# A change to a kernel

A Trainium2 kernel in raw Bass for eight cores. Each change is traced through the code before it is run; then its result is given, and at the end why.

## The inputs

From the reference program:

~~~python
D_MODEL = 1024
BATCH = 8
SEQ = 2048
DEPTH = 1
PLE_DIM = 256
D_FF = 2816
CONV_CH = 512
CONV_K = 3
SSM_WIDTH = 512
SSM_GROUP = 16
SSM_GROUPS = SSM_WIDTH // SSM_GROUP
SSM_STATE = 64
ALPHA = (2.0 * DEPTH) ** 0.25
BETA = (8.0 * DEPTH) ** -0.25
LN_EPS = 1e-5
IN_COLS = 3 * CONV_CH + SSM_WIDTH + 2 * D_MODEL
def setup_inputs(seed: int = 0) -> dict:
    key = jax.random.key(seed)
    ks = jax.random.split(key, 40)
    f32 = jnp.float32
    nrm = lambda k, shape, s: (jax.random.normal(k, shape, f32) * s)
    L = DEPTH
    def gain(k):
        return 1.0 + nrm(k, (L, D_MODEL), 0.01)
    def bias(k, n=D_MODEL):
        return nrm(k, (L, n), 0.01)
    n_idx = jnp.arange(SSM_STATE, dtype=f32)
    lam_re = -0.5 + nrm(ks[20], (L, SSM_GROUPS, SSM_STATE), 0.01)
    lam_im = math.pi * n_idx[None, None, :] + nrm(ks[21], (L, SSM_GROUPS, SSM_STATE), 0.01)
    log_step = jax.random.uniform(ks[22], (L, SSM_GROUPS), f32,
                                  math.log(0.001), math.log(0.1))
    return {
        "x": jax.random.normal(ks[0], (BATCH, SEQ, D_MODEL), f32),
        "p": jax.random.normal(ks[1], (DEPTH, BATCH, SEQ, PLE_DIM), f32),
        "ffn1_w_in": nrm(ks[2], (L, D_MODEL, 2 * D_FF), D_MODEL ** -0.5),
        "ffn1_w_out": nrm(ks[3], (L, D_FF, D_MODEL), BETA * D_FF ** -0.5),
        "ln1_g": gain(ks[4]),
        "ln1_b": bias(ks[5]),
        "mix_w_in": nrm(ks[6], (L, D_MODEL, IN_COLS), D_MODEL ** -0.5),
        "conv_w": nrm(ks[7], (L, CONV_K, CONV_CH), CONV_K ** -0.5),
        "conv_b": bias(ks[8], CONV_CH),
        "conv_w_out": nrm(ks[9], (L, CONV_CH, D_MODEL), BETA * CONV_CH ** -0.5),
        "ssm_lam_re": lam_re,
        "ssm_lam_im": lam_im,
        "ssm_log_step": log_step,
        "ssm_b_re": nrm(ks[23], (L, SSM_GROUPS, SSM_STATE, SSM_GROUP), (2.0 * SSM_GROUP) ** -0.5),
        "ssm_b_im": nrm(ks[24], (L, SSM_GROUPS, SSM_STATE, SSM_GROUP), (2.0 * SSM_GROUP) ** -0.5),
        "ssm_c_re": nrm(ks[25], (L, SSM_GROUPS, SSM_GROUP, SSM_STATE), (2.0 * SSM_STATE) ** -0.5),
        "ssm_c_im": nrm(ks[26], (L, SSM_GROUPS, SSM_GROUP, SSM_STATE), (2.0 * SSM_STATE) ** -0.5),
        "ssm_d": nrm(ks[27], (L, SSM_GROUPS, SSM_GROUP), 1.0),
        "ssm_w_glu": nrm(ks[28], (L, SSM_WIDTH, 2 * D_MODEL), BETA * SSM_WIDTH ** -0.5),
        "mix_w_out": nrm(ks[29], (L, D_MODEL, D_MODEL), BETA * D_MODEL ** -0.5),
        "ln2_g": gain(ks[10]),
        "ln2_b": bias(ks[11]),
        "ffn2_w_in": nrm(ks[12], (L, D_MODEL, 2 * D_FF), D_MODEL ** -0.5),
        "ffn2_w_out": nrm(ks[13], (L, D_FF, D_MODEL), BETA * D_FF ** -0.5),
        "ln3_g": gain(ks[14]),
        "ln3_b": bias(ks[15]),
        "ple_w_in": nrm(ks[16], (L, PLE_DIM, D_MODEL), BETA * PLE_DIM ** -0.5),
        "ple_w_gate": nrm(ks[17], (L, D_MODEL, D_MODEL), D_MODEL ** -0.5),
        "ln4_g": gain(ks[18]),
        "ln4_b": bias(ks[19]),
    }
~~~

## The kernel

This version passes the check below. Parts that the changes do not touch are left out, as marked.

~~~python
import math
from contextlib import ExitStack
import numpy as np
import concourse.bass as bass
import concourse.mybir as mybir
from concourse.bass_utils import run_bass_kernel_spmd
F32 = mybir.dt.float32
BF16 = mybir.dt.bfloat16
U8 = mybir.dt.uint8
AF = mybir.ActivationFunctionType
ALU = mybir.AluOpType
D = 1024
SEQ = 2048
DFF = 2816
NF = DFF // 128
NJ = NF // 2
PLE = 256
ALPHA = 2.0 ** 0.25
EPS = 1e-5
NCORES = 8
PT_AFTER = (32, 33, 34, 35)
CAST_AFTER = (33, 34, 35)
TP_AFTER = (37, 39, 41, 42)
PRE = 4
ROT_BEHIND = (1, 4, 6, 7)
CAST_BEHIND = {0: 3, 1: 4, 2: 5, 4: 6, 5: 7}
MERGE = [(ft, th) for ft in (2, 3, 0, 1, 4, 5, 6, 7) for th in range(2)]
MERGE_N = {u: i for i, u in enumerate(MERGE)}
WCH = [(0, 6), (6, 12), (12, 17), (17, 22)]
KB = 1024
def chunk_of(k):
    return [i for i, (a, b) in enumerate(WCH) if a <= k < b][0]
def mixer_order():
    def cc(ct):
        return [("cc", ct, th) for th in range(2)]
    def cb(ct):
        return [("cb", ct, th) for th in range(2)]
    def gx(ft):
        return [("gx", ft, th) for th in range(2)]
    def gc(ft):
        return [("gc", ft, th) for th in range(2)]
    def su(a, b):
        return [("su", s) for s in range(a, b)]
    def half(th):
        return [("cc", 0, th), ("cc", 1, th)]
# ... lines 46 to 50 left out
    for ft, th in MERGE:
        out += [("gs", ft, th), ("ga", ft, th)]
    return out
CCN = {k[1:]: i for i, k in enumerate([k for k in mixer_order() if k[0] == "cc"])}
def units(m, st):
    n = 4 + st
    return [(f, th) for th in range(2) for f in range(n)] + [(f, th) for f in range(n, NF) for th in range(2)]
UNITS = {(m, st): units(m, st) for m in range(2) for st in range(2)}
UN = {(m, st) + u: i for m, st in UNITS for i, u in enumerate(UNITS[m, st])}
def psum_order():
    out = []
    def unit(m, st, i):
        out.append(("f", m, st) + UNITS[m, st][i])
        if m == 0 and st == 0 and i in PT_AFTER:
            out.append(("pt", PT_AFTER.index(i)))
        if m == 0 and st == 0 and i in TP_AFTER:
            out.append(("tp", TP_AFTER.index(i)))
# ... lines 68 to 87 left out
        for s in range(8):
            out.append(("o", m, 1, s))
            if s > 0:
                out.append(("t", m, 3, s - 1))
            for e in embed_at.get(s, ()):
                out += [("pg", m, e), ("pe", m, e)]
        out[-1:] = [("t", m, 3, 7), ("pe", m, 6), ("pg", m, 7), ("pe", m, 7)]
    return out
PSN = {k: i for i, k in enumerate(psum_order())}
ONE_BANK = ("su", "cb", "ut", "st", "gx", "ga", "t")
def banks_of_uses():
    out, last, seen, b = {}, {}, [0] * 8, 0
    for k in psum_order():
        n = 1 if k[0] in ONE_BANK or k[0] == "gc" and k[2] < PRE else 2
        if b + n > 8:
            b = 0
        out[k] = (b, seen[b], [p for p in {last[i]: 0 for i in range(b, b + n) if i in last}])
        seen[b] += 1
        last.update((i, k) for i in range(b, b + n))
        b = (b + n) % 8
    return out
BANKS = banks_of_uses()
def weight_order():
    out = []
    for m in range(2):
        a, b, c = ((0, 1, 2), (1, 0, 2))[m]
        if m == 0:
            out += [(("f", 0, 0, j), j % 3) for j in range(NJ)]
        else:
            out += [(("f", 1, 0, j), (0, 3, 2, 1)[j] if j < 4 else (0, 2, 1)[(j - 4) % 3]) for j in range(NJ)]
        out += [(("cc", m, 0), c), (("su", m), a), (("cb", m), b), (("cc", m, 1), c)]
        out += [(("gc", m, 0), a), (("gc", m, 1), c), (("gc", m, 2), b), (("gc", m, 3), a)]
        out += [(("gs", m, 1), b), (("gs", m, 0), a), (("gs", m, 2), c), (("gs", m, 3), b)]
        out += [(("f", m, 1, j), (a, b, c)[j % 3]) for j in range(NJ)]
        out += [(("pg", m, 0), c), (("pg", m, 1), b)]
    return out
WSLOT = dict(weight_order())
WKEYS = [k for k, _ in weight_order()]
WN = {k: [j for j in WKEYS if WSLOT[j] == WSLOT[k]].index(k) for k in WKEYS}
FWN = {k: [j for j in WKEYS if WSLOT[j] == WSLOT[k] and j[0] == "f"].index(k) for k in WKEYS if k[0] == "f"}
def last_use_of_weights(key):
    if key[0] == "f":
        return ("f", key[1], key[2], 2 * key[3] + 1, 1)
    if key[0] == "cc":
        return ("cc", key[1], 2 * key[2] + 1, 1)
    if key[0] == "su":
        return ("su", key[1], 7)
    if key[0] == "cb":
        return ("cb", key[1], 3, 1)
    if key[0] == "gc":
        return ("gc", key[1], 2 * key[2] + 1, 1)
    if key[0] == "gs":
        return ("ga", key[1], 2 * key[2] + 1, 1)
    return ("pg", key[1], 7)
LN_SEQ = [{"o": (k[1], 2 * k[-2]), "mo": (k[1], 1), "pe": (k[1], 3)}[k[0]] + (k[-1],)
          for k in psum_order() if k[0] in ("o", "mo", "pe")]
LN_N = {k: i for i, k in enumerate(LN_SEQ)}
def tile_no(m, ln, s):
    return LN_N[m, ln, s]
def build_program():
    nc = bass.Bass("TRN2", target_bir_lowering=False)
    es = ExitStack()
    def din(name, shape):
        return nc.dram_tensor(name, list(shape), F32, kind="ExternalInput").ap()
    x_d = din("x", (SEQ, D))
    xt_d = din("x_t", (2, 2, 128, 4096))
    pt_d = din("p_t", (2, 128, 2048))
    wi_d = [din("ffn%d_w_in" % i, (NJ, 128, 4096)) for i in (1, 2)]
    wo_d = [din("ffn%d_w_out" % i, (128, NF, D)) for i in (1, 2)]
    lng_d = [din("ln%d_g" % i, (1, D)) for i in range(1, 5)]
    lnb_d = [din("ln%d_b" % i, (1, D)) for i in range(1, 5)]
    mcc_d = din("mix_w_cc_ch", (2, 128, 4096))
    msu_d = din("mix_w_su", (128, 4096))
    mcb_d = din("mix_w_cb", (128, 4096))
    mgc_d = din("mix_w_g_conv", (4, 128, 3072))
    mgs_d = din("mix_w_g_ssm", (4, 128, 4096))
    mwo_d = din("mix_w_out", (128, 8, D))
    pwg_d = din("ple_w_gate", (2, 128, 4096))
    pwi_d = din("ple_w_in", (128, 2048))
    lam_d = din("ssm_lam_step", (128, 48))
    bc_d = din("ssm_b_c", (128, 1024))
    dsk_d = din("ssm_d", (128, 32))
    cw_d = din("conv_w_b", (128, 16))
    cs_d = nc.dram_tensor("phasors", [128, 2, 16, 128], F32).ap()
    out_d = nc.dram_tensor("out", [SEQ, D], F32, kind="ExternalOutput").ap()
    OFF = {}
    cur = 0
    for name, nbytes in (("X", 32 * KB), ("XT", 16 * KB), ("GB", 8 * KB), ("R1", 44 * KB), ("R2", 44 * KB),
                         ("R3", 24 * KB), ("S5C", 24 * KB), ("MISC", 16000)):
        OFF[name] = cur
        cur += nbytes
    arena = es.enter_context(nc.sbuf_tensor("arena", [128, cur], U8))
    def view(off, dtype, shape):
        n = 1
        for s in shape:
            n *= s
        a = arena[:, off:off + n * (4 if dtype == F32 else 2)].bitcast(dtype)
        if len(shape) == 1:
            return a
        names = " ".join("d%d" % i for i in range(len(shape)))
        kw = {"d%d" % i: shape[i] for i in range(len(shape) - 1)}
        return a.rearrange("p (%s) -> p %s" % (names, names), **kw)
    mo = OFF["MISC"]
    def misc(shape, dtype=F32):
        nonlocal mo
        n = 1
        for s in shape:
            n *= s
        v = view(mo, dtype, shape)
        mo = (mo + n * (4 if dtype == F32 else 2) + 63) // 64 * 64
        return v
    R1o, R2o = OFF["R1"], OFF["R2"]
    X = view(OFF["X"], F32, [8, 1024])
    XT = view(OFF["XT"], BF16, [8, 1024])
    GB = view(OFF["GB"], F32, [2, 1024])
    H = view(R1o, BF16, [NF, 1024])
    WOUT = view(R2o, BF16, [NF, 1024])
    WS = [view(OFF["R3"] + 8 * KB * i, BF16, [4096]) for i in range(3)] + [view(R2o + 36 * KB, BF16, [4096])]
    WS8 = [w.rearrange("p (k c) -> p k c", k=8) for w in WS]
    TOEP = view(OFF["S5C"], BF16, [32, 128])
    PT = view(OFF["S5C"] + 8 * KB, BF16, [32, 2, 64])
    QB = view(OFF["S5C"] + 16 * KB, BF16, [16, 2, 128])
    CSP = view(OFF["S5C"], F32, [2, 16, 129])
    IDF = misc([128])
    IDB = misc([128], BF16)
    XBo = mo
    MASK4 = misc([512])
    PWR = misc([2, 16, 8])
    mo = max(mo, XBo + 4 * KB)
    XB = [view(XBo + 2 * KB * i, BF16, [1024]) for i in range(2)]
    CW = misc([4, 4])
    VH = misc([2, 4, 2])
    SC = misc([16, 2])
    RHO = misc([16])
    P128 = misc([2, 16])
    CT = misc([2, 16, 2])
    DSK = misc([32])
    LNS = [misc([6]) for _ in range(2)]
    HALFPI = misc([1])
    ZZ1o = mo
    SM = misc([22, 16])
    PW = misc([2, 16, 9])
    mo = ZZ1o + 4160
    TO = mo
    TMPA = [misc([512]) for _ in range(2)]
    EPS4 = misc([1])
    EPS1 = misc([1])
    EPS16 = misc([1])
    MHALF = misc([1])
    ZEROS = misc([128], BF16)
    assert mo <= OFF["MISC"] + 16000
    GBs = view(OFF["GB"], F32, [6, 16, 16])
    PN = view(OFF["X"], F32, [16, 2, 128])
    QN = view(OFF["X"] + 16 * KB, F32, [16, 2, 128])
    PNB = view(OFF["X"] + 16 * KB, BF16, [16, 2, 128])
    TMASK = view(OFF["X"] + 24 * KB, F32, [2, 4, 128])
    TA = view(R2o, F32, [16, 128])
    (LR, LI, LS, DT, AA, TH, MAG, ZR, ZI, T1, T2, T3, T4,
     AR, DEN, WR, WI, ER, NI, IR, II) = [SM[:, i, :] for i in range(21)]
    CS = view(R1o, F32, [2, 16, 128])
    SU4 = view(R1o + 16 * KB, BF16, [32, 8, 16])
    UT = view(R1o + 24 * KB, BF16, [32, 128])
    V = view(R1o + 32 * KB, F32, [16, 2, 128])
    TR = [view(R1o + 48 * KB + 4 * KB * i, F32, [4, 2, 128]) for i in range(2)]
    SBF = view(R1o + 56 * KB, BF16, [16, 2, 128])
    CBZ = view(R1o + 64 * KB, BF16, [4, 1024])
    VV = [view(R1o + 72 * KB + 5 * KB * i, F32, [10, 128]) for i in range(2)]
    ZZ = [view(R1o + 82 * KB, F32, [8, 128]), view(ZZ1o, F32, [8, 128])]
    M1 = [view(o, F32, [1024]) for o in [R1o + 16 * KB, R1o + 20 * KB, OFF["GB"], OFF["GB"] + 4 * KB] +
          [R1o + 72 * KB + 4 * KB * i for i in range(4)]]
    WMO = view(R1o, BF16, [8, 1024])
    MT = [view(R1o + 24 * KB + 4 * KB * i, F32, [2, 512]) for i in range(2)]
    MG = view(R1o + 32 * KB, BF16, [8, 1024])
    STM = view(R1o + 48 * KB, BF16, [8, 512])
    ST_ = view(R1o + 56 * KB, BF16, [4, 1024])
    HF = view(R1o, F32, [NF, 512])
    WPI, PTT = [H[:, 6:22, 128 * i:128 * i + 128].rearrange("p (k a) c -> p k a c", k=2) for i in range(2)]
    GB4 = [HF[:, 6:22, 64 * i:64 * i + 64] for i in (2, 3)]
    EEp = [view(ZZ1o, F32, [16, 64]), HF[:, 6:22, 256:320]]
    T0 = view(TO, F32, [1024])
    JUNK = view(ZZ1o, BF16, [1024])
    T_LN = [[T0, T0], [view(R1o + o * KB, F32, [1024]) for o in (16, 20)], [T0, T0]]
    PSALL = es.enter_context(nc.psum_tensor("psall", [128, 4096], F32))
    def bank(key, h=0):
        b = BANKS[key][0] + h
        return PSALL[:, 512 * b:512 * b + 512]
    def pair(key):
        b = BANKS[key][0]
        return PSALL[:, 512 * b:512 * b + 1024]
    def sem(name):
        return es.enter_context(nc.semaphore(name))
    s_full = sem("psum_full")
    s_free = [sem("psum_free%d" % i) for i in range(8)]
    s_x = [sem("x_loaded%d" % i) for i in range(8)]
    s_out = [sem("out_stored%d" % i) for i in range(8)]
    s_gb = sem("gb_loaded")
    s_gb4 = sem("gb4_loaded")
    s_p = sem("p_loaded")
    s_wpi = sem("ple_w_in_loaded")
    s_xt = [sem("xt_loaded%d" % i) for i in range(2)]
    s_xt_k = sem("xt_second_half_loaded")
    s_last = sem("last_half_tile_done")
    s_ws = [sem("weights%d" % i) for i in range(4)]
    s_wb = [sem("second_weights%d" % i) for i in range(4)]
    s_wo = [sem("wout%d" % i) for i in range(4)]
    s_wmo = sem("wmo")
    s_par = sem("lam_loaded")
    s_bc = sem("bc_loaded")
    s_cs = [sem("phasors_stored"), sem("phasors_loaded")]
    s_pw = sem("scratch_free")
    s_const = sem("constants")
    s_idf = sem("masks")
    s_v = sem("dve_steps")
    s_a = sem("act_steps")
    s_sq = sem("square_done")
    s_var = sem("variance_done")
    s_z4 = sem("ple_sum_done")
    s_rstd = sem("rstd_done")
    s_vs = sem("mixer_variance_scaled")
    s_y = sem("ln_done")
    s_xb = sem("xb_cast")
    s_ptan = sem("pro_act")
    s_ptdv = sem("pro_dve")
    s_tm = sem("mixer_tmp")
    s_sbf = sem("sbf_done")
    s_silu = sem("silu_done")
    s_sig = sem("sigmoid_done")
    s_conv = sem("conv_done")
    s_z0 = sem("conv_first_term")
    def full(eng, key):
        eng.wait_ge(s_full, PSN[key] + 1)
    def free(ins, key):
        ins.then_inc(s_free[BANKS[key][0]], 1)
    def wait_freed(eng, key):
        eng.wait_ge(s_free[BANKS[key][0]], BANKS[key][1] + 1)
    x_v = x_d.rearrange("(m c s) d -> m c s d", m=2, s=8)
    o_v = out_d.rearrange("(m c s) d -> m c s d", m=2, s=8)
    def sp_program(sp):
        sp.dma_start(out=SM[:, 0:3, :].rearrange("p a b -> p (a b)"), in_=lam_d).then_inc(s_par, 16)
        full(sp, ("f", 0, 0) + UNITS[0, 0][3])
        sp.dma_start(out=GBs[:, 0:4, :, :].rearrange("p a b c -> p (a b c)"), in_=bc_d).then_inc(s_bc, 16)
        sp.dma_start(out=DSK, in_=dsk_d).then_inc(s_bc, 16)
        sp.dma_start(out=CW.rearrange("p a b -> p (a b)"), in_=cw_d).then_inc(s_bc, 16)
        sp.wait_ge(s_pw, 1)
        sp.dma_start(out=cs_d, in_=CSP[:, :, :, 0:128]).then_inc(s_cs[0], 16)
        for m in range(2):
            for ln in range(3):
                if ln == 1:
                    if m == 0:
                        sp.wait_ge(s_cs[0], 16)
                    full(sp, ("o", m, 0, 7))
                    sp.dma_start(out=CS, in_=cs_d).then_inc(s_cs[1], 16)
                if ln == 1:
                    sp.wait_ge(s_tm, 16 * m + 4)
                elif ln == 2:
                    sp.wait_ge(s_y, tile_no(m, 1, 7) + 1)
                elif m == 1:
                    sp.wait_ge(s_y, tile_no(0, 2, 7) + 1)
                else:
                    sp.wait_ge(s_ptdv, 2)
                sp.dma_start(out=GB[:, 0, :], in_=lng_d[ln][0].partition_broadcast(128)).then_inc(s_gb, 16)
                sp.dma_start(out=GB[:, 1, :], in_=lnb_d[ln][0].partition_broadcast(128)).then_inc(s_gb, 16)
                if ln == 0:
                    if m == 0:
                        wait_freed(sp, ("tp", 3))
                    else:
                        full(sp, ("f", 1, 0, 8, 0))
                    for s in range(8):
                        if m == 1:
                            sp.wait_ge(s_out[s], 16)
                        elif s == 1:
                            full(sp, ("f", 0, 0, NF - 1, 1))
                        sp.dma_start(out=X[:, s, :], in_=x_v[m, :, s, :]).then_inc(s_x[s], 16)
            for i, src in enumerate((lng_d[3], lnb_d[3])):
                full(sp, ("o", m, 1, 2 + i))
                sp.dma_start(out=GB4[i], in_=src[0].partition_broadcast(128).rearrange("p (a b) -> p a b", a=16)
                             ).then_inc(s_gb4, 16)
            for s in range(8):
                a = 0
                if m == 1 and s == 7:
                    a = 512
                    sp.wait_ge(s_last, 1)
                    sp.dma_start(out=o_v[m, :, s, 0:a], in_=X[:, s, 0:a]).then_inc(s_out[s], 16)
                sp.wait_ge(s_y, tile_no(m, 3, s) + 1)
                sp.dma_start(out=o_v[m, :, s, a:1024], in_=X[:, s, a:1024]).then_inc(s_out[s], 16)
        for s in range(8):
            sp.wait_ge(s_out[s], 32 if s < 7 else 48)
    def pool_program(pool):
        def load_f(m, st, j, halves=(0, 1)):
            key = ("f", m, st, j)
            i, n = WSLOT[key], WN[key]
            if n > 0:
                full(pool, last_use_of_weights([k for k in WKEYS if WSLOT[k] == i][n - 1]))
            for h in halves:
                pool.dma_start(out=WS[i][:, 2048 * h:2048 * h + 2048],
                               in_=wi_d[st][j][:, 2048 * h:2048 * h + 2048]).then_inc((s_ws, s_wb)[h][i], 16)
        def load(key, src):
            i, n = WSLOT[key], WN[key]
            if n > 0:
                full(pool, last_use_of_weights([k for k in WKEYS if WSLOT[k] == i][n - 1]))
            n = 3072 if key[0] == "gc" else 4096
            pool.dma_start(out=WS[i][:, 0:n], in_=src).then_inc(s_ws[i], 16)
        def load_wout(st, ci):
            a, b = WCH[ci]
            pool.dma_start(out=WOUT[:, a:b, :], in_=wo_d[st][:, a:b, :]).then_inc(s_wo[ci], 16)
        def load_xt(m, th, a=0, b=512):
            pool.dma_start(out=XT[:, :, th * 512 + a:th * 512 + b],
                           in_=xt_d[m, th].rearrange("p (k c) -> p k c", k=8)[:, :, a:b]).then_inc(s_xt[th], 16)
        def rstd(m, ln, s):
            n = tile_no(m, ln, s)
            st = LNS[n % 2]
            pool.wait_ge(s_var, n + 1)
            if ln == 1:
                pool.tensor_scalar(st[:, 3:4], st[:, 3:4], 1.0 / 1024, 16 * EPS, ALU.mult, ALU.add).then_inc(s_vs, 1)
                pool.wait_ge(s_vs, 8 * m + s + 1)
            pool.tensor_tensor(st[:, 5:6], st[:, 3:4], MHALF, ALU.pow).then_inc(s_rstd, 1)
        load_f(0, 0, 0, (0,))
        for h, s_half in enumerate((s_xt[0], s_xt_k)):
            pool.dma_start(out=XT[:, 4 * h:4 * h + 4, 0:512],
                           in_=xt_d[0, 0].rearrange("p (k c) -> p k c", k=8)[:, 4 * h:4 * h + 4, :]).then_inc(s_half, 16)
        load_f(0, 0, 0, (1,))
        load_f(0, 0, 1)
        load_xt(0, 1)
        load_f(0, 0, 2)
        pool.wait_ge(s_const, 1)
        pool.affine_select(out=IDF, in_=IDF, pattern=[[-1, 128]], compare_op=ALU.is_equal, fill=0.0,
                           base=0, channel_multiplier=1).then_inc(s_idf, 1)
        mk = MASK4.rearrange("p (a b c) -> p a b c", a=4, b=8)
        pool.affine_select(out=mk, in_=mk, pattern=[[0, 4], [16, 8], [0, 16]], compare_op=ALU.is_ge,
                           fill=0.0, base=15, channel_multiplier=-1).then_inc(s_idf, 1)
        for m in range(2):
            for st in range(2):
                for j in range(NJ):
                    ahead = 4 if m == 1 and st == 0 else 3
                    if j + ahead < NJ:
                        load_f(m, st, j + ahead)
                    if j % 2 == 0 and j < 8:
                        if j == 0 and st == 0 and m == 1:
                            full(pool, ("o", 0, 1, 7))
                        if j == 6 and st == 0 and m == 1:
                            full(pool, last_use_of_weights(("f", 1, 0, 1)))
                        if j == 0 and st == 1:
                            full(pool, ("mo", m, 7))
                        ci = j // 2 if m + st > 0 else (1, 2, 3, 0)[j // 2]
                        if m + st == 0 and ci == 0:
                            pool.wait_ge(s_ptdv, 2)
                        load_wout(st, ci)
                if st == 0:
                    load(("cc", m, 0), mcc_d[0])
                    load(("su", m), msu_d)
                    load(("cb", m), mcb_d)
                    for s in range(8):
                        rstd(m, 0, s)
                    load(("cc", m, 1), mcc_d[1])
                    for q in range(4):
                        load(("gc", m, q), mgc_d[q])
                    load(("gs", m, 1), mgs_d[1])
                    load(("gs", m, 0), mgs_d[0])
                    pool.wait_ge(s_sbf, 4 * m + 4)
                    pool.dma_start(out=WMO, in_=mwo_d).then_inc(s_wmo, 16)
                    load(("gs", m, 2), mgs_d[2])
                    load(("gs", m, 3), mgs_d[3])
                    for j in range(3):
                        load_f(m, 1, j)
                    for s in range(8):
                        rstd(m, 1, s)
            for hf in range(2):
                load(("pg", m, hf), pwg_d[hf])
            if m == 0:
                load_f(1, 0, 0)
            for _, ln, s in [k for k in LN_SEQ if k[0] == m and k[1] >= 2]:
                if ln == 2 and s == 0:
                    full(pool, ("o", m, 1, 0))
                    pool.dma_start(out=WPI, in_=pwi_d.rearrange("p (k a c) -> p k a c", k=2, a=8)).then_inc(s_wpi, 16)
                if ln == 2 and s == 1:
                    full(pool, ("o", m, 1, 1))
                    pool.dma_start(out=PTT, in_=pt_d[m].rearrange("p (k a c) -> p k a c", k=2, a=8)).then_inc(s_p, 16)
                if m == 0 and ln == 2 and s == 7:
                    full(pool, ("o", 0, 1, 7))
                    load_f(1, 0, 1)
                if m == 0 and ln == 3 and s == 3:
                    full(pool, ("pg", 0, 3))
                    load_xt(1, 0)
                if m == 0 and ln == 3 and s == 6:
                    full(pool, ("pg", 0, 6))
                    load_xt(1, 1, 0, 384)
                if m == 0 and ln == 3 and s == 7:
                    full(pool, ("pg", 0, 7))
                    load_xt(1, 1, 384, 512)
                    load_f(1, 0, 2)
                    load_f(1, 0, 3)
                rstd(m, ln, s)
    def pe_program(pe):
        order = iter(psum_order())
        def take(key):
            assert next(order) == key, key
            for p in BANKS[key][2]:
                wait_freed(pe, p)
        def weights(key):
            i = WSLOT[key]
            pe.wait_ge(s_ws[i], 16 * (WN[key] + 1))
            return i
        def transposes(m, ln, s):
            key = ("t", m, ln, s)
            pe.wait_ge(s_xb, 24 * m + 8 * (ln - 1) + s + 1)
            take(key)
            psb = bank(key).bitcast(BF16)
            for k in range(8):
                ins = pe.transpose(psb[:, k * 128:(k + 1) * 128], XB[s % 2][:, k * 128:(k + 1) * 128], IDB)
            ins.then_inc(s_full, 1)
        def ffn_unit(m, st, f, th):
            key = ("f", m, st, f, th)
            wkey = ("f", m, st, f // 2)
            w = WS[weights(wkey)][:, 2048 * (f % 2):2048 * (f % 2) + 2048].rearrange("p (k c) -> p k c", k=8)
            if f % 2 == 1:
                pe.wait_ge(s_wb[WSLOT[wkey]], 16 * (FWN[wkey] + 1))
            if f == 0 and st == 0:
                pe.wait_ge(s_xt[th], 16 * (m + 1) + 16 * m * th)
            if f == 0 and st == 1:
                for i in range(4):
                    wait_freed(pe, ("t", m, 2, 4 * th + i))
            take(key)
            for h in range(2):
                for k in range(8):
                    if (m, st, f, th, h, k) == (0, 0, 0, 0, 0, 4):
                        pe.wait_ge(s_xt_k, 16)
                    ins = pe.matmul(bank(key, h), lhsT=w[:, k, 128 * h:128 * h + 128], rhs=XT[:, k, th * 512:(th + 1) * 512],
                                    start=k == 0, stop=k == 7)
            ins.then_inc(s_full, 1)
        def ffn_out(m, st, s):
            key = ("o", m, st, s)
            take(key)
            for h in range(2):
                for k in range(NF):
                    if s % 4 == 0 and h == 0:
                        wait_freed(pe, ("f", m, st, k, s // 4))
                    if s == 0 and h == 0 and k in (0, 6, 12, 17):
                        pe.wait_ge(s_wo[chunk_of(k)], 16 * (2 * m + st + 1))
                    ins = pe.matmul(bank(key, h), lhsT=H[:, k, s * 128:(s + 1) * 128],
                                    rhs=WOUT[:, k, h * 512:(h + 1) * 512], start=k == 0, stop=k == NF - 1)
            ins.then_inc(s_full, 1)
        def tables_pt(q):
            if q == 0:
                pe.wait_ge(s_ptdv, 1)
                pe.wait_ge(s_idf, 2)
                pe.wait_ge(s_const, 2)
            take(("pt", q))
            for i in range(8):
                gp, ri = 4 * q + i // 2, i % 2
                ins = pe.transpose(pair(("pt", q))[:, i * 128:(i + 1) * 128], PN[:, gp, ri, :], IDF)
            ins.then_inc(s_full, 1)
        def tables_tp(q):
            if q == 0:
                pe.wait_ge(s_ptan, 5)
            take(("tp", q))
            for par in range(2):
                sl = slice(par * 64, (par + 1) * 64)
                for gpl in range(4):
                    gp = 4 * q + gpl
                    for ri in range(2):
                        ins = pe.matmul(bank(("tp", q), par)[:, gpl * 128:(gpl + 1) * 128], lhsT=PNB[sl, gp, ri, :],
                                        rhs=QB[sl, gp, ri, :], start=ri == 0, stop=ri == 1)
            ins.then_inc(s_full, 1)
        def mixer_use(m, key):
            kind, full_key = key[0], (key[0], m) + key[1:]
            b0 = bank(full_key, 0)
            b1 = bank(full_key, 1) if kind not in ONE_BANK and not (kind == "gc" and key[1] < PRE) else b0
            if kind == "su":
                s = key[1]
                w = WS8[weights(("su", m))]
                wait_freed(pe, ("t", m, 1, s))
                take(full_key)
                for k in range(8):
                    ins = pe.matmul(b0, lhsT=XT[:, k, s * 128:(s + 1) * 128], rhs=w[:, k, :],
                                    start=k == 0, stop=k == 7)
            elif kind == "cc":
                ct, th = key[1:]
                w = WS8[weights(("cc", m, ct // 2))]
                if ct == 0:
                    for i in range(4):
                        wait_freed(pe, ("t", m, 1, 4 * th + i))
                take(full_key)
                for h in range(2):
                    c0 = 256 * h + (ct % 2) * 128
                    for k in range(8):
                        ins = pe.matmul(bank(full_key, h), lhsT=w[:, k, c0:c0 + 128],
                                        rhs=XT[:, k, th * 512:(th + 1) * 512], start=k == 0, stop=k == 7)
            elif kind == "cb":
                ct, th = key[1:]
                w = WS8[weights(("cb", m))]
                take(full_key)
                for k in range(8):
                    ins = pe.matmul(b0, lhsT=w[:, k, ct * 128:(ct + 1) * 128],
                                    rhs=XT[:, k, th * 512:(th + 1) * 512], start=k == 0, stop=k == 7)
            elif kind == "ut":
                q = key[1]
                if q == 0:
                    for s in range(4, 8):
                        wait_freed(pe, ("su", m, s))
                take(full_key)
                psb = b0.bitcast(BF16)
                for gl in range(8):
                    ins = pe.transpose(psb[:, gl * 128:(gl + 1) * 128],
                                       SU4[:, 8 * q + gl, :, :].rearrange("p s j -> p (s j)"), IDB)
            elif kind == "e":
                q = key[1]
                wait_freed(pe, ("ut", m, q))
                take(full_key)
                for gpl in range(4):
                    for par in range(2):
                        g = 2 * (4 * q + gpl) + par
                        for ri in range(2):
                            c0 = gpl * 256 + ri * 128
                            ins = pe.matmul(pair(full_key)[par * 64:(par + 1) * 64, c0:c0 + 128],
                                            lhsT=PT[:, g, ri, :], rhs=UT[:, g, :], start=True, stop=True)
            elif kind == "gx":
                ft, th = key[1:]
                w = WS[weights(("gc", m, ft // 2))][:, 1536 * (ft % 2):1536 * (ft % 2) + 1024]
                wgc = w.rearrange("p (k c) -> p k c", k=8)
                take(full_key)
                for k in range(8):
                    ins = pe.matmul(b0, lhsT=wgc[:, k, :], rhs=XT[:, k, th * 512:(th + 1) * 512],
                                    start=k == 0, stop=k == 7)
            elif kind == "gc":
                ft, th = key[1:]
                hs = slice(th * 512, (th + 1) * 512)
                w = WS[weights(("gc", m, ft // 2))][:, 1536 * (ft % 2):1536 * (ft % 2) + 1536]
                wgc = w[:, 0:1024].rearrange("p (k c) -> p k c", k=8)
                wco = w[:, 1024:1536].rearrange("p (k c) -> p k c", k=4)
                if ft == 0 and th == 0:
                    for i in range(4):
                        wait_freed(pe, ("cb", m, 2 + i // 2, i % 2))
                take(full_key)
                if ft >= PRE:
                    for k in range(8):
                        pe.matmul(b0, lhsT=wgc[:, k, :], rhs=XT[:, k, hs], start=k == 0, stop=k == 7)
                for k in range(4):
                    ins = pe.matmul(b1, lhsT=wco[:, k, :], rhs=CBZ[:, k, hs], start=k == 0, stop=k == 3)
            elif kind == "y":
                q = key[1]
                take(full_key)
                for par in range(2):
                    pe.matmul(bank(full_key, par).rearrange("p (a b) -> p a b", a=4), lhsT=ZEROS, rhs=TOEP[:, 0:4, :],
                              start=True, stop=False)
                    for gpl in range(4):
                        g = 2 * (4 * q + gpl) + par
                        pe.matmul(bank(full_key, par)[:, gpl * 128:(gpl + 1) * 128], lhsT=UT[:, g, :],
                                  rhs=TOEP[:, g, :], start=False, stop=False)
                pe.wait_ge(s_sbf, 4 * m + q + 1)
                for gpl in range(4):
                    gp = 4 * q + gpl
                    for ri in range(2):
                        for par in range(2):
                            sl = slice(par * 64, (par + 1) * 64)
                            ins = pe.matmul(bank(full_key, par)[:, gpl * 128:(gpl + 1) * 128], lhsT=SBF[sl, gp, ri, :],
                                            rhs=QB[sl, gp, ri, :], start=False, stop=gpl == 3 and ri == 1)
            elif kind == "st":
                kt = key[1]
                wait_freed(pe, ("y", m, kt))
                take(full_key)
                psb = b0.bitcast(BF16)
                for t in range(8):
                    ins = pe.transpose(psb[:, t * 128:(t + 1) * 128], STM[:, t, kt * 128:(kt + 1) * 128], IDB)
            elif kind == "gs":
                ft, th = key[1:]
                hs = slice(th * 512, (th + 1) * 512)
                w = WS[weights(("gs", m, ft // 2))][:, 2048 * (ft % 2):2048 * (ft % 2) + 2048]
                wgs = w[:, 0:1024].rearrange("p (k c) -> p k c", k=8)
                wgb = w[:, 1536:2048].rearrange("p (k c) -> p k c", k=4)
                take(full_key)
                for k in range(8):
                    pe.matmul(b0, lhsT=wgs[:, k, :], rhs=XT[:, k, hs], start=k == 0, stop=k == 7)
                if (ft, th) == MERGE[0]:
                    for kt in range(4):
                        wait_freed(pe, ("st", m, kt))
                for k in range(4):
                    ins = pe.matmul(b1, lhsT=wgb[:, k, :], rhs=ST_[:, k, hs], start=k == 0, stop=k == 3)
            else:
                ft, th = key[1:]
                hs = slice(th * 512, (th + 1) * 512)
                c0 = 2048 * (ft % 2) + 1024
                wga = WS[weights(("gs", m, ft // 2))][:, c0:c0 + 512].rearrange("p (k c) -> p k c", k=4)
                take(full_key)
                for k in range(4):
                    ins = pe.matmul(b0, lhsT=wga[:, k, :], rhs=ST_[:, k, hs], start=k == 0, stop=k == 3)
            ins.then_inc(s_full, 1)
        def mix_out(m, s):
            key = ("mo", m, s)
            if s == 0:
                pe.wait_ge(s_wmo, 16 * (m + 1))
            if s % 4 == 0:
                pe.wait_ge(s_tm, 16 * m + 15 + s // 4)
            take(key)
            for h in range(2):
                for k in range(8):
                    ins = pe.matmul(bank(key, h), lhsT=MG[:, k, s * 128:(s + 1) * 128],
                                    rhs=WMO[:, k, h * 512:(h + 1) * 512], start=k == 0, stop=k == 7)
            ins.then_inc(s_full, 1)
        def gate(m, s):
            key = ("pg", m, s)
            sl = [weights(("pg", m, 0)), weights(("pg", m, 1))]
            wait_freed(pe, ("t", m, 3, s))
            take(key)
            for hf in range(2):
                for k in range(8):
                    ins = pe.matmul(bank(key, hf), lhsT=XT[:, k, s * 128:(s + 1) * 128],
                                    rhs=WS8[sl[hf]][:, k, :], start=k == 0, stop=k == 7)
            ins.then_inc(s_full, 1)
        def embed(m, s):
            key = ("pe", m, s)
            if s == 0:
                pe.wait_ge(s_p, 16 * (m + 1))
                pe.wait_ge(s_wpi, 16 * (m + 1))
            take(key)
            for hf in range(2):
                for kt in range(2):
                    ins = pe.matmul(bank(key, hf).rearrange("p (a c) -> p a c", a=4), lhsT=PTT[:, kt, s, :],
                                    rhs=WPI[:, kt, 4 * hf:4 * hf + 4, :], start=kt == 0, stop=kt == 1)
            ins.then_inc(s_full, 1)
        for key in psum_order():
            kind = key[0]
            if kind == "f":
                ffn_unit(*key[1:])
            elif kind == "pt":
                tables_pt(key[1])
            elif kind == "tp":
                tables_tp(key[1])
            elif kind == "o":
# ... lines 716 to 726 left out
    def act_program(act):
        def evac_t(m, ln, s):
            key = ("t", m, ln, s)
            full(act, key)
            free(act.activation(out=XT[:, :, s * 128:(s + 1) * 128],
                                in_=bank(key).bitcast(BF16).rearrange("p (a b) -> p a b", a=8), func=AF.Copy), key)
        def square(m, l, s, src_key):
            n = tile_no(m, l, s)
            if src_key is None:
                act.wait_ge(s_z4, 8 * m + s + 1)
            else:
                wait_freed(act, src_key)
            if s >= 2 and l in (0, 2):
                full(act, ("t", m, l + 1, s - 2))
            x, unused = X[:, s, :], JUNK if l == 1 else XB[s % 2]
            if l == 3:
                x, unused = x.rearrange("p (a b) -> p a b", a=16), EEp[s % 2]
            act.activation(out=unused, in_=x, func=AF.Square, accum_out=LNS[n % 2][:, 4:5]).then_inc(s_sq, 1)
        def cast(m, l, s):
            n = tile_no(m, l, s)
            act.wait_ge(s_y, n + 1)
            act.activation(out=XB[s % 2], in_=X[:, s, :], func=AF.Copy).then_inc(s_xb, 1)
        def tables_pt(q):
            key = ("pt", q)
            full(act, key)
            if q == 0:
                act.wait_ge(s_cs[0], 16)
            for i in range(4):
                gp = 4 * q + i
                ins = act.activation(out=PT[:, 2 * gp:2 * gp + 2, :, :],
                                     in_=pair(key)[:, i * 256:(i + 1) * 256].rearrange(
                                         "p (ri par n) -> p par ri n", ri=2, par=2), func=AF.Copy)
            free(ins, key)
        def tables_cast(i):
            if i < 2:
                act.wait_ge(s_ptdv, 2)
                act.activation(out=QB[:, 8 * i:8 * i + 8], in_=QN[:, 8 * i:8 * i + 8], func=AF.Copy).then_inc(s_ptan, 1)
            else:
                act.wait_ge(s_ptan, 4)
                for h in range(2):
                    ins = act.activation(out=PNB[:, 8 * h:8 * h + 8], in_=PN[:, 8 * h:8 * h + 8], func=AF.Copy)
                ins.then_inc(s_ptan, 1)
        def ffn_unit(m, st, f, th):
# ... lines 770 to 782 left out
            if u >= 2:
                wait_freed(act, ("f", m, st) + UNITS[m, st][u - 2])
            act.activation(out=TMPA[u % 2], in_=bank(key, 0), func=AF.Silu).then_inc(s_silu, 1)
            if m == 0 and st == 0 and u in CAST_AFTER:
                tables_cast(CAST_AFTER.index(u))
        def mixer_use(m, key):
            kind, full_key = key[0], (key[0], m) + key[1:]
            b0 = bank(full_key, 0)
            b1 = bank(full_key, 1) if kind not in ONE_BANK and not (kind == "gc" and key[1] < PRE) else b0
            if kind == "su":
                full(act, full_key)
# ... lines 794 to 834 left out
            elif kind == "y":
# ... lines 836 to 839 left out
                for par in range(2):
                    ins = act.activation(
                        out=STM[:, :, 128 * q:128 * q + 128].rearrange("p t (g two i) -> p two g t i", two=2, i=16)[:, par],
                        in_=bank(full_key, par).rearrange("p (g t i) -> p g t i", g=4, t=8),
                        func=AF.Gelu_apprx_tanh)
                free(ins, full_key)
# ... lines 846 to 857 left out
        def gate(m, s):
            key = ("pg", m, s)
            full(act, key)
            if s >= 2:
                act.wait_ge(s_z4, 8 * m + s - 1)
                act.wait_ge(s_sq, tile_no(m, 3, s - 2) + 1)
            free(act.activation(out=EEp[s % 2], in_=pair(key).rearrange("p (a b) -> p a b", a=16), func=AF.Sigmoid), key)
        act.wait_ge(s_const, 2)
        for key in psum_order():
# ... lines 867 to 905 left out
    def dve_program(dve):
        nv = 0
        def chain(ins):
            nonlocal nv
            ins.then_inc(s_v, 1)
            nv += 1
            dve.wait_ge(s_v, nv)
        def tt(o, a, b, op):
            chain(dve.tensor_tensor(o, a, b, op))
        def ts(o, a, s1, s2, op0, op1=None):
            if s2 is None:
                chain(dve.tensor_scalar(o, a, s1, None, op0))
            else:
                chain(dve.tensor_scalar(o, a, s1, s2, op0, op1))
        def cp(o, a):
            chain(dve.tensor_copy(o, a))
        def ln_sum(m, l, s, src, src_key, scal, eps, before=None):
# ... lines 923 to 944 left out
            def variance():
                dve.wait_ge(s_sq, n + 1)
                if l == 1:
                    dve.scalar_tensor_tensor(out=st[:, 3:4], in0=st[:, 1:2], scalar=st[:, 0:1], in1=st[:, 4:5],
                                             op0=ALU.mult, op1=ALU.add).then_inc(s_var, 1)
                    return
                dve.scalar_tensor_tensor(out=st[:, 3:4], in0=st[:, 4:5], scalar=1.0 / 1024, in1=st[:, 2:3],
                                         op0=ALU.mult, op1=ALU.subtract).then_inc(s_var, 1)
# ... lines 953 to 976 left out
        def prologue():
# ... lines 978 to 982 left out
            def square(n):
                for _ in range(n):
                    tt(T1, ZR, ZR, ALU.mult)
                    tt(T2, ZI, ZI, ALU.mult)
                    tt(T3, ZR, ZI, ALU.mult)
                    tt(ZR, T1, T2, ALU.subtract)
                    ts(ZI, T3, 2.0, None, ALU.mult)
            def unit_length():
                tt(T1, ZR, ZR, ALU.mult)
                tt(T2, ZI, ZI, ALU.mult)
                tt(T1, T1, T2, ALU.add)
                ts(T1, T1, -0.5, 1.5, ALU.mult, ALU.add)
                tt(ZR, ZR, T1, ALU.mult)
                tt(ZI, ZI, T1, ALU.mult)
            def cmul(orr, oi, ar, ai, br, bi, t1, t2):
                tt(orr, ar, br, ALU.mult)
                tt(t1, ai, bi, ALU.mult)
                tt(orr, orr, t1, ALU.subtract)
                tt(oi, ar, bi, ALU.mult)
                tt(t2, ai, br, ALU.mult)
                tt(oi, oi, t2, ALU.add)
            def doubling(tab, n, t):
                br = tab[:, 0, :, n:n + 1].broadcast_to([128, 16, n])
                bi = tab[:, 1, :, n:n + 1].broadcast_to([128, 16, n])
                cmul(tab[:, 0, :, n + 1:2 * n + 1], tab[:, 1, :, n + 1:2 * n + 1],
                     tab[:, 0, :, 1:n + 1], tab[:, 1, :, 1:n + 1], br, bi, t, t)
# ... lines 1009 to 1065 left out
            def wide(x):
                return x.unsqueeze(2).broadcast_to([128, 16, 16])
# ... lines 1068 to 1071 left out
            def v4(ap):
                return ap.rearrange("p g (s j) -> p g s j", s=8)
            def pw_b(pw, ri):
                return pw[:, ri, :, :].unsqueeze(3).broadcast_to([128, 16, 8, 16])
            def bc_b(x):
                return x.unsqueeze(2).broadcast_to([128, 16, 8, 16])
# ... lines 1078 to 1080 left out
            PWQ = PW[:, :, :, 1:9]
# ... lines 1082 to 1108 left out
        def tables_tp(q):
            key = ("tp", q)
            full(dve, key)
            msk = MASK4.rearrange("p (a b) -> p a b", a=4).unsqueeze(1).broadcast_to([128, 2, 4, 128])
            tt(TMASK, pair(key).rearrange("p (a b c) -> p a b c", a=2, b=4), msk, ALU.mult)
            for gpl in range(4):
                for par in range(2):
                    g = 2 * (4 * q + gpl) + par
                    ins = dve.scalar_tensor_tensor(out=TOEP[:, g, :], in0=IDF, scalar=DSK[:, g:g + 1],
                                                   in1=TMASK[:, par, gpl, :], op0=ALU.mult, op1=ALU.add)
            free(ins, key)
            wait_freed(dve, key)
        steps = prologue()
        def ffn_unit(m, st, f, th):
            u = UN[m, st, f, th]
            key = ("f", m, st, f, th)
            full(dve, key)
            dve.wait_ge(s_silu, (2 * m + st) * 44 + 8 * (m + st) + u + 1)
            free(dve.tensor_tensor(H[:, f, th * 512:(th + 1) * 512], TMPA[u % 2], bank(key, 1), ALU.mult), key)
            if m == 0 and st == 0:
                next(steps, None)
                if u == PT_AFTER[0]:
                    assert next(steps, "end") == "end"
# ... lines 1132 to 1150 left out
        def rotate_out(m, q):
            g4 = slice(4 * q, 4 * q + 4)
            cr = CS[:, 0, g4, 1:128].unsqueeze(2).broadcast_to([128, 4, 2, 127])
            ci = CS[:, 1, g4, 1:128].unsqueeze(2).broadcast_to([128, 4, 2, 127])
            v = V[:, g4, :, 0:127]
            t0, t1 = [t[:, :, :, 0:127] for t in (TR if q < 3 else (V[:, 0:4], V[:, 4:8]))]
            tt(t0, v, cr, ALU.mult)
            tt(t1, v, ci, ALU.mult)
            cp(SBF[:, g4, :, 0], SC[:, g4, :])
            tt(SBF[:, g4, 0, 1:128], t0[:, :, 0, :], t1[:, :, 1, :], ALU.subtract)
            dve.tensor_tensor(SBF[:, g4, 1, 1:128], t0[:, :, 1, :], t1[:, :, 0, :], ALU.add).then_inc(s_sbf, 1)
            dve.wait_ge(s_sbf, 4 * m + q + 1)
        def carry(m):
            last = V[:, :, :, 127]
            tt(CT[:, 0], last, P128[:, 0, :].unsqueeze(2).broadcast_to([128, 16, 2]), ALU.mult)
            tt(CT[:, 1], last, P128[:, 1, :].unsqueeze(2).broadcast_to([128, 16, 2]), ALU.mult)
            tt(SC[:, :, 0], CT[:, 0, :, 0], CT[:, 1, :, 1], ALU.subtract)
            tt(SC[:, :, 1], CT[:, 0, :, 1], CT[:, 1, :, 0], ALU.add)
        def conv(m, ct):
            v, z = VV[ct % 2], ZZ[ct % 2]
            for th in range(2):
                wait_freed(dve, ("cc", m, ct, th))
            dve.wait_ge(s_z0, 4 * m + ct + 1)
            for r, k in ((1, 1), (0, 0)):
                chain(dve.scalar_tensor_tensor(out=z, in0=v[:, r:r + 8, :], scalar=CW[:, ct, k:k + 1], in1=z,
                                               op0=ALU.mult, op1=ALU.add))
        def mixer_use(m, key):
            kind, full_key = key[0], (key[0], m) + key[1:]
            b0 = bank(full_key, 0)
            b1 = bank(full_key, 1) if kind not in ONE_BANK and not (kind == "gc" and key[1] < PRE) else b0
            if kind == "cc":
                ct, th = key[1:]
# ... lines 1183 to 1229 left out
        def embed(m, s, before):
            key = ("pe", m, s)
            full(dve, key)
            wait_freed(dve, ("pg", m, s))
            free(dve.tensor_tensor(EEp[s % 2], pair(key).rearrange("p (a b) -> p a b", a=16), EEp[s % 2], ALU.mult), key)
            wait_freed(dve, key)
            ln_sum(m, 3, s, EEp[s % 2], None, ALPHA, EPS1, before)
# ... lines 1237 to 1249 left out
        for key in psum_order():
# ... lines 1251 to 1281 left out
_NC_CACHE = {}
def kernel(**inputs):
# ... lines 1284 to 1288 left out
    def rows(a):
        return a.reshape(-1, 128, a.shape[1]).transpose(1, 0, 2)
    def flat(a, lead):
        return np.ascontiguousarray(a).reshape(a.shape[:lead] + (-1,))
    def by_state(a):
        return a.reshape((16, 2, 64) + a.shape[2:]).transpose((1, 2, 0) + tuple(range(3, a.ndim + 1))).reshape(
            (128, 16) + a.shape[2:])
# ... lines 1296 to 1307 left out
    def per_ft(parts, q):
        return np.concatenate([flat(a[:, :, c0 + 128 * ft:c0 + 128 * ft + 128], 1) for ft in (2 * q, 2 * q + 1)
                               for a, c0 in parts], axis=1)
# ... lines 1311 to 1319 left out
    shared["ssm_d"] = np.ascontiguousarray(np.tile(f["ssm_d"].T, (8, 1)))
# ... lines 1321 to 1334 left out
~~~

## The check

Each version is built for the chip and then run in the instruction-level simulator with its race detector on. The run must end, and the outputs must be finite and agree with the reference within bounds. A version can fail by a data race, a semaphore race, a deadlock, NaN or inf, wrong values, a read of memory that it has not written, or a refusal by the build. The simulator fills memory that was never written with NaN and refuses most reads of bytes that still belong to an earlier tile.

## Change 1, to the kernel above

~~~diff
--- before.py
+++ after.py
@@ -407,7 +407,9 @@
                            in_=xt_d[0, 0].rearrange("p (k c) -> p k c", k=8)[:, 4 * h:4 * h + 4, :]).then_inc(s_half, 16)
         load_f(0, 0, 0, (1,))
         load_f(0, 0, 1)
-        load_xt(0, 1)
+        for h, s_half in enumerate((s_xt[1], s_xt_k)):
+            pool.dma_start(out=XT[:, 4 * h:4 * h + 4, 512:1024],
+                           in_=xt_d[0, 1].rearrange("p (k c) -> p k c", k=8)[:, 4 * h:4 * h + 4, :]).then_inc(s_half, 16)
         load_f(0, 0, 2)
         pool.wait_ge(s_const, 1)
         pool.affine_select(out=IDF, in_=IDF, pattern=[[-1, 128]], compare_op=ALU.is_equal, fill=0.0,
@@ -507,12 +509,14 @@
                 for i in range(4):
                     wait_freed(pe, ("t", m, 2, 4 * th + i))
             take(key)
-            for h in range(2):
-                for k in range(8):
-                    if (m, st, f, th, h, k) == (0, 0, 0, 0, 0, 4):
-                        pe.wait_ge(s_xt_k, 16)
-                    ins = pe.matmul(bank(key, h), lhsT=w[:, k, 128 * h:128 * h + 128], rhs=XT[:, k, th * 512:(th + 1) * 512],
-                                    start=k == 0, stop=k == 7)
+            hk = [(h, k) for h in range(2) for k in range(8)]
+            if (m, st, f) == (0, 0, 0):
+                hk.sort(key=lambda i: i[1] // 4)
+            for h, k in hk:
+                if (m, st, f, h, k) == (0, 0, 0, 0, 4):
+                    pe.wait_ge(s_xt_k, 16 * th + 16)
+                ins = pe.matmul(bank(key, h), lhsT=w[:, k, 128 * h:128 * h + 128], rhs=XT[:, k, th * 512:(th + 1) * 512],
+                                start=k == 0, stop=k == 7)
             ins.then_inc(s_full, 1)
         def ffn_out(m, st, s):
             key = ("o", m, st, s)
~~~

### Trace

1. The diff, in order.
   - Hunk 1, `pool_program`: `load_xt(0, 1)`, one DMA into `XT[:, 0:8, 512:1024]` on `s_xt[1]`, becomes two DMAs. `XT[:, 0:4, 512:1024]` counts on `s_xt[1]` and `XT[:, 4:8, 512:1024]` on `s_xt_k`.
   - Hunk 2, PE `ffn_unit`: the h/k loops become a list `hk`, sorted by `k // 4` for `(m, st, f) == (0, 0, 0)`. The wait on `s_xt_k` now fires for both `th`, with target `16 * th + 16`. PSUM pair, `WS` and `XT` operands are named as before.

2. Shapes of the new DMAs. `xt_d[0, 1]` is (128, 4096), viewed as [128, 8, 512]; the slice `4 * h:4 * h + 4` gives [128, 4, 512]. The destination `XT[:, 4h:4h+4, 512:1024]` is also [128, 4, 512]. h = 0 covers k 0 to 3 and h = 1 covers k 4 to 7, so all eight k blocks of the second half are written once. The cast from fp32 to bf16 is issued from the pool queue, which the Trainium skill's DMA page requires for a cast. Nothing is out of bounds.

3. Does the sorted order upset accumulation? For f = 0 the order is (0,0)..(0,3), (1,0)..(1,3), (0,4)..(0,7), (1,4)..(1,7). `start=k == 0` falls on the first matmul of each h and `stop=k == 7` on its last. The two groups are open together, but `bank(key, h)` gives bank b and bank b + 1, since "f" is not in `ONE_BANK` and takes two banks. A start clears bits in its own 2 KiB bank only, so h = 1 does not clear h = 0. The final `ins` is (1,7), the last issued matmul, and it carries the increment of `s_full`; matmuls complete in program order. For every other f, `hk` is the old order. This place closes.

4. Does each reader of k 4 to 7 stand behind the wait? The condition `(m, st, f, h, k) == (0, 0, 0, 0, 4)` is met at the ninth matmul, before (0,4), and (1,4) follows on the same queue. Before it, k 0 to 3 of both h read data covered by `pe.wait_ge(s_xt[th], 16 * (m + 1) + 16 * m * th)`, which is 16 for m = 0 and either th. The weights: f = 0 is even and uses `WS[..][:, 0:2048]`, covered by `s_ws`. Later units f = 1 to 3 at th = 0 come after unit (0,0) on the PE queue, and `units` with n = 4 places (0, th 1) after (3, th 0). So every read is placed behind a wait; whether that wait means what it says is the next question.

5. Totals on `s_xt[1]`. m = 0 adds 16 through the first new DMA. m = 1 adds 16 with `load_xt(1, 1, 0, 384)` and 16 with `load_xt(1, 1, 384, 512)`, total 48. The PE asks for 16·2 + 16·1·1 = 48. The count agrees, and the wait for 48 needs all of them.

6. Totals on `s_xt_k`. Before the change one DMA added 16 and one wait asked for 16. Now the Pool queue issues: `load_f(0,0,0,(0,))`; A1 on `s_xt[0]`; A2 (k 4 to 7, columns 0:512) on `s_xt_k`; `load_f(0,0,0,(1,))`; `load_f(0,0,1)`; B1 on `s_xt[1]`; B2 (k 4 to 7, columns 512:1024) on `s_xt_k`; `load_f(0,0,2)`. The final total is 32, and the waits are 16 at th = 0 and 32 at th = 1. No wait starves, so there is no deadlock.

7. Can the wait for 16 be met by anything but A2? That needs A2 and B2 in flight together. Between them stand three weight DMAs and B1. `load_f` waits only under `if n > 0`; slots for j = 0 and j = 1 are 0 and 1 with `WN` = 0, so it issues no wait. The first `pool.wait_ge` is `s_const`, after B2. Nothing makes the Pool queue wait for A2 before B2 is issued, and B2 does not depend on the PE passing its wait.

8. Does a shared queue order the two completions? The Trainium skill's DMA page says no: a DMA's 16 comes from up to 16 engines finishing independently, and completion is not FIFO per issuing engine. It warns of exactly this form: with two DMAs in flight on one semaphore, a wait for the first DMA's multiple of 16 can pass on increments of the second. With, say, 12 engines of A2 done and 4 engines of B2 done, `s_xt_k` is 16 and the PE reads `XT[:, 4:8, 0:512]` while some partitions of A2 have not landed. The suspicion stands: the wait for 16 can be met by different increments.

9. Is this form used and harmless elsewhere in the printed code? `s_gb4`, `s_bc` and the m = 1 part of `s_xt[1]` gather several DMAs on one semaphore, but where the waits are printed, as on `s_xt[1]` at 48, the target is the full total, which no subset reaches. Slot semaphores `s_ws` and `s_wb` take a second DMA only behind `full(pool, last_use_of_weights(...))`, after the earlier count was consumed. `s_x` has one semaphore per tile. An intermediate target with a later DMA unordered behind it is new on `s_xt_k`.

10. The th = 1 wait for 32 needs both A2 and B2 in full, so it is sound on its own. The reads at th = 0 are the exposed ones.

11. Omitted lines: parts of ACT `ffn_unit`, `psum_order` and others are unseen, but neither the Pool queue nor the PE unit touched here depends on them.

12. Weighing. Shapes, banks, totals and accumulation hold. The one fault is that `pe.wait_ge(s_xt_k, 16)` can be satisfied by a mixture of A2's and B2's increments, since nothing orders B2 behind A2's completion or behind the wait. A race detector should report this as a semaphore race at the first unit. The stale read of `XT` follows from the same cause. If the detector took the queue's DMAs as completing in order, the version would pass; the stated rule is against that.

Verdict before the run: it fails with a semaphore race (chance of passing: 9 in 100).

### Result

The version failed with a semaphore race.

~~~text
SemaphoreRace: PE (I-551) waits for semaphore $131 xt_second_half_loaded >= 16, which can be met by Pool (I-152) (incremented it to 16) and also by Pool (I-157) (incremented it to 32): on hardware the wait may pass after either.
~~~

## Trying a fix

Steps 7 and 8 found it: PE I-551 is the th = 0 wait on $131 (`s_xt_k`) for 16, Pool I-152 is A2 and Pool I-157 is B2. B2 needs a semaphore of its own, since holding Pool behind A2 would serialize the loads.

~~~diff
--- before.py
+++ after.py
@@ -287,4 +287,5 @@
     s_xt = [sem("xt_loaded%d" % i) for i in range(2)]
     s_xt_k = sem("xt_second_half_loaded")
+    s_xt_k1 = sem("xt_second_half_loaded1")
     s_last = sem("last_half_tile_done")
     s_ws = [sem("weights%d" % i) for i in range(4)]
@@ -408,5 +409,5 @@
         load_f(0, 0, 0, (1,))
         load_f(0, 0, 1)
-        for h, s_half in enumerate((s_xt[1], s_xt_k)):
+        for h, s_half in enumerate((s_xt[1], s_xt_k1)):
             pool.dma_start(out=XT[:, 4 * h:4 * h + 4, 512:1024],
                            in_=xt_d[0, 1].rearrange("p (k c) -> p k c", k=8)[:, 4 * h:4 * h + 4, :]).then_inc(s_half, 16)
@@ -515,5 +516,5 @@
             for h, k in hk:
                 if (m, st, f, h, k) == (0, 0, 0, 0, 4):
-                    pe.wait_ge(s_xt_k, 16 * th + 16)
+                    pe.wait_ge((s_xt_k, s_xt_k1)[th], 16)
                 ins = pe.matmul(bank(key, h), lhsT=w[:, k, 128 * h:128 * h + 128], rhs=XT[:, k, th * 512:(th + 1) * 512],
                                 start=k == 0, stop=k == 7)
~~~

Each of the two semaphores now receives exactly 16 from one DMA, and its wait asks for 16, so no other increment can meet either wait. B1 is alone on `s_xt[1]` until the m = 1 loads, which stand behind `full(pool, ("pg", 0, 6))`. The kernel needs one more semaphore; message number $131 and the printed list leave room below 256. The sorted matmuls use separate banks. A fault hidden behind the first report is the remaining risk. Chance of passing: 94 in 100.

The patched version passed the check.

The run confirms the cause: with `s_xt_k1` for the second DMA and a target of 16 for each `th`, the race is gone and no further fault shows in the check; the patched version was not run on a chip. The patch cures the fault and adds no wait, so it holds back neither the Pool queue nor the PE further. It keeps the split load and the sorted matmuls and gives up one more semaphore.

## Why change 1 failed

The rule is in the message and in the Trainium skill's DMA page: two DMAs in flight may not share a semaphore when a wait asks for less than their joint total and the second DMA is ordered neither after that wait nor after the increments that the wait counts, since up to 16 engines post their increments independently. Before the change `s_xt_k` had one DMA and one wait, for its full total. A chip would be exposed too: by that page, early completions of the second DMA can fill the count while part of the first is still stale. How often that would happen was not run.

The trace in hindsight. The verdict was right. Steps 7 and 8 decided it: no wait separates the two DMAs, and the shared queue does not order their completion. The message settles the doubt left in step 12 about whether the detector would take the queue's DMAs as completing in order: it does not. The totals in steps 5 and 6 recount to 48 on `s_xt[1]` and 32 on `s_xt_k`. The sorted matmul order of step 3 stands unchanged in the patched version, which passed. Step 11 says too much: the order and the banks of the PE's units come from `psum_order`, part of which is left out, so the PE unit does depend on it. The race does not turn on that, since the Pool queue reaches the second DMA without a wait whatever that order is.

To carry over. When a change puts a second DMA on a semaphore that already has a waiter, check whether anything orders its increments after that wait, or after the increments that the wait counts. If neither holds, give the second DMA a semaphore of its own, add such an ordering, or let the waiter ask for the full total.
